# A change to a kernel

A Trainium2 kernel in raw Bass. Each change is traced through the code before it is run; then its result is given, and at the end why.

## The inputs

From the reference program:

~~~python
D_MODEL = 1024
BATCH = 1
SEQ = 512
DEPTH = 2
DEC_BATCH = 8
DEC_SEQ = 1
PAST_LEN = 2048
PAGE_SIZE = 128
EPS = 1e-6
N_SUB = 3
MACARON_W = 0.5
D_FF = 2816
HG_HEADS = 8
HG_KEY = 128
HG_VAL = 128
HG_WIDTH = HG_HEADS * HG_VAL
HG_CHUNK = 64
SSM_HEADS = 16
SSM_HEAD_DIM = 64
SSM_INNER = SSM_HEADS * SSM_HEAD_DIM
SSM_GROUPS = 4
SSM_STATE = 128
SSM_CONV = 4
SSM_CONV_CH = SSM_INNER + 2 * SSM_GROUPS * SSM_STATE
SSM_CHUNK = 64
AB_SIZES = (HG_HEADS * HG_KEY, HG_HEADS * HG_KEY, HG_WIDTH, HG_WIDTH, SSM_INNER, SSM_CONV_CH, SSM_HEADS)
AB_IN = sum(AB_SIZES)
AB_OUT = HG_WIDTH + SSM_INNER
MLA_HEADS = 16
MLA_Q_RANK = 512
MLA_KV_RANK = 256
MLA_NOPE = 128
MLA_ROPE = 64
MLA_V = 128
MLA_SCALE = (MLA_NOPE + MLA_ROPE) ** -0.5
ROPE_THETA = 10000.0
Q_BLOCK = 128
kernel_name = "hgrn2_ssd_mla_macaron_adaln_step"
F32 = jnp.float32
~~~

The reference program's inputs, by name, type and shape:

~~~text
x_prompt: float32 [1, 512, 1024]
x_sample: float32 [8, 1, 1024]
c_prompt: float32 [1, 1024]
c_sample: float32 [8, 1024]
state_hgrn: float32 [8, 8, 128, 128]
state_ssm: float32 [8, 16, 128, 64]
state_conv: float32 [8, 3, 2048]
cache_ckv: float32 [160, 128, 256]
cache_kpe: float32 [160, 128, 64]
page_table: int32 [8, 16]
ada_w: float32 [2, 1024, 9216]
ada_b: float32 [2, 9216]
norm_pre: float32 [2, 3, 1024]
norm_post: float32 [2, 3, 1024]
ffn_wg: float32 [2, 2, 1024, 2816]
ffn_wu: float32 [2, 2, 1024, 2816]
ffn_wd: float32 [2, 2, 2816, 1024]
w_in_ab: float32 [1024, 7184]
w_out_ab: float32 [2048, 1024]
hg_lb_logits: float32 [3, 1024]
hg_norm: float32 [1024]
ssm_conv_w: float32 [4, 2048]
ssm_conv_b: float32 [2048]
ssm_dt_bias: float32 [16]
ssm_a_log: float32 [16]
ssm_d: float32 [16]
ssm_norm: float32 [1024]
mla_w_dq: float32 [1024, 512]
mla_g_q: float32 [512]
mla_w_uq: float32 [512, 3072]
mla_w_dkv: float32 [1024, 320]
mla_g_kv: float32 [256]
mla_w_uk: float32 [256, 16, 128]
mla_w_uv: float32 [256, 16, 128]
mla_w_o: float32 [2048, 1024]
~~~

## The kernel

This version passes the check below. Parts that the changes do not touch are left out, as marked.

~~~python
from contextlib import ExitStack
import numpy as np
import concourse.bass as bass
from concourse import mybir
F32 = mybir.dt.float32
F32R = mybir.dt.float32r
BF16 = mybir.dt.bfloat16
I32 = mybir.dt.int32
ALU = mybir.AluOpType
ACT = mybir.ActivationFunctionType
AX_X = mybir.AxisListType.X
P = 128
D = 1024
DC = D // P
NP_ = 512
NB = 8
T = NP_ + NB
HT = T // 2
FC = 2816 // P
NSEQ = 1 + NB
NMOD = 3 * DC
EPS = 1e-6
CH = 128
NCH = NP_ // CH
LEVELS = (64, 32, 16, 8, 4, 2, 1)
HG = 8
SG_ = 4
GH = 4
HD = 64
MH = 16
RC = 2
ROPE = 64
PAGE = 128
NPAGE = 16
PAST = PAGE * NPAGE
QR_ = 32
QUARTERS = P // QR_
PAGE_W = 4 * PAGE + 64
SCALE = float((128 + 64) ** -0.5)
NEG = -1e30
_COLS = {}
_WIDTH = []
for _table, _entries in enumerate((
        (("ident", P), ("ones", P), ("fold", P), ("eps", 1), ("scratch", 1)),
        (("reset", NP_), ("sel", NB * P), ("sel16", 16 * P), ("causal", P), ("neg", P), ("cos", T), ("sin", T),
         ("perm", P), ("own", NB * NB)))):
    _at = 0
    for _name, _n in _entries:
        _COLS[_name] = (_table, _at, _at + _n)
        _at += _n
    _WIDTH.append(_at)
def constants():
    tables = [np.zeros((P, n), np.float32) for n in _WIDTH]
    def put(name, a):
        t, a0, a1 = _COLS[name]
        tables[t][:a.shape[0], a0:a1] = a.reshape(a.shape[0], a1 - a0)
    r = np.arange(P)
    put("ident", np.eye(P))
# ... lines 59 to 66 stand in the diff
    put("sel16", sel16)
    put("causal", (r[:, None] <= r[None, :]).astype(np.float32))
    put("neg", np.where(r[None, :] <= r[:, None], 0.0, NEG))
    half = ROPE // 2
    inv = (10000.0 ** (-np.arange(half, dtype=np.float32) / half)).astype(np.float32)
    pos = np.concatenate([np.arange(NP_), np.full(NB, PAST)]).astype(np.float32)
    ang = (inv[:, None] * pos[None]).astype(np.float32)
    put("cos", np.tile(np.cos(ang), (4, 1)))
    put("sin", np.concatenate([-np.sin(ang), np.sin(ang)] * 2))
    perm = np.zeros((P, P))
    perm[(r // ROPE) * ROPE + (r + half) % ROPE, r] = 1
    put("perm", perm)
    put("fold", (r[:, None] % QR_ == r[None, :] % QR_).astype(np.float32))
    own = np.full((QR_, NB, NB), NEG)
    own[:, np.arange(NB), np.arange(NB)] = 0
    put("own", own)
    masks = np.zeros((P, len(LEVELS), QR_), np.int32)
    s, u = r[:, None], r[:, None] // QR_ * QR_ + r[None, 0:QR_]
    for n, m in enumerate(LEVELS):
        masks[:, n] = (s // (2 * m) == u // (2 * m)) & ((s // m) % 2 == 0) & ((u // m) % 2 == 1)
    return tables[0], tables[1], masks
FFN0_DONE, HGRN_DONE, FFN3_DONE = 2, 4, 9
WS = 24
LOADS = {}
def _plan():
    LOADS["mod"] = 0
    n = NMOD // 3
    for layer in range(2):
        for sub in range(3):
            s = layer * 3 + sub
            if sub != 1:
                LOADS["up", s] = n
                n += FC
            elif layer == 0:
                LOADS["hgrn"] = n
                n += 2 * HG
                LOADS["ssm"] = n
                n += 2 * SG_
            else:
                LOADS["latent"] = n
                n += 3
                LOADS["pairs"] = n
                n += MH // 2
                LOADS["heads"] = n
                n += MH // 2
                LOADS["uv"] = n
                n += 2
            LOADS["down", s] = n
            n += DC
    return n
_plan()
def build_program(nc, A, O):
    ctx = ExitStack()
    with ctx:
# ... lines 121 to 130 left out
        PS = ctx.enter_context(nc.psum_tensor("PS", [P, 8, 512], F32))
        CT = sb("consts", [P, _WIDTH[0]])
# ... lines 133 to 137 left out
        R = sb("inv_rms", [P, T])
# ... lines 139 to 141 left out
        CS = sb("silu_c", [P, DC, QR_])
# ... lines 143 to 148 left out
        HGRN_END = 18304
        PARTS, (WH, WB, WL_, SILU), (CT2, MSK) = shared(
            "weight_parts", _WIDTH[1] + len(LEVELS) * P,
            [("w_hi", [P, 2, DC * P], F32R), ("w_bf", [P, 2, DC * P], BF16), ("w_rest", [P, 2, DC * P], BF16),
             ("gate", [P, 2, T], F32)],
            [("mixer_consts", [P, _WIDTH[1]], F32), ("level_masks", [P, len(LEVELS), QR_], I32)])
        BIG, (GH_, GB, GL, MST), (_, OCH, OCB, SQ), (_, GHH, _, GHB, GHL, GWL) = shared(
            "arena", 23600,
            [("gu_hi", [P, FC, T], F32R), ("gu_bf", [P, FC, T], BF16), ("gu_rest", [P, FC, T], BF16),
             ("mod_space", [P, 3 * P + 2 * DC * NSEQ], F32)],
            [("heads", [P, 2 * DC, T], F32), ("heads_hi", [P, 2 * DC, T], F32R), ("heads_bf", [P, 2 * DC, T], BF16),
             ("squares", [P, 2, T], F32)],
            [("hgrn_heads", [P, DC, T], F32), ("hgrn_in_hi", [P, DC, T], F32R),
             ("hgrn_space", [P, HGRN_END - 2 * DC * T], F32), ("hgrn_in_bf", [P, DC, T], BF16),
             ("hgrn_in_rest", [P, DC, T], BF16), ("hgrn_w_rest", [P, 2, DC * P], BF16)])
        def const(name, rows=P):
            table, a0, a1 = _COLS[name]
            return (CT, CT2)[table][0:rows, a0:a1]
        IDENT, ONES = const("ident"), const("ones")
        class Arena:
            def __init__(self, t, start=0):
                self.t, self.at = t, start
            def take(self, *shape, rows=P):
                n = int(np.prod(shape))
                ap = self.t[0:rows, self.at:self.at + n]
                self.at += n
                assert self.at <= self.t.shape[1], self.at
                if len(shape) == 1:
                    return ap
                names = "abcd"[:len(shape)]
                return ap.rearrange(f"p ({' '.join(names)}) -> p {' '.join(names)}",
                                    **{k: v for k, v in zip(names, shape)})
        NORMED = Arena(BIG).take(DC, T)
        ar = Arena(MST)
        MS = ar.take(3 * P)
        CR = ar.take(DC, NSEQ)
        CE = ar.take(DC, NSEQ)
        ar = Arena(BIG)
        OC = ar.take(16, T)
        mix0 = ar.at
        LB = ar.take(3, HG)
        LMX = ar.take(HG)
        HVEC = ar.take(3, HG)
        HP = ar.take(3)
        E2 = ar.take(T)
        QS, KK, FG, GS = ar.take(T), ar.take(T), ar.take(T), ar.take(T)
        E2R = ar.take(T)
        BB = ar.take(NP_)
        KD = ar.take(NP_)
        KDT = ar.take(NCH, P)
# ... lines 199 to 210 stand in the diff
        S0 = ar.take(NB, P)
        VK = ar.take(NB, P)
        assert ar.at <= HGRN_END
        ar = Arena(BIG, mix0)
        CW = ar.take(SG_, 4, 5)
        CWG = ar.take(4, 5)
        DSK = ar.take(SG_, 2)
        SNW = ar.take(SG_, 2)
        DSN = ar.take(4)
        DTW = ar.take(DC, 16)
        SMS = ar.take(4, rows=16)
        DT = ar.take(T, rows=16)
        LA = ar.take(T, rows=16)
        DTT = ar.take(NCH, 16)
        BT = ar.take(NCH, 16)
        DTS = ar.take(16, rows=NB)
        DTG = ar.take(NCH, GH)
        BTG = ar.take(NCH, GH)
        DTSG = ar.take(GH, rows=NB)
        SELG = ar.take(GH, P, rows=16)
        XR = ar.take(4, T)
        DTV, DTE = XR[0:16, 0, :], XR[0:16, 1, :]
        CV = ar.take(4, T)
        STC = ar.take(4, 3, NB)
        GZ = ar.take(2, T)
        XD = ar.take(NCH, GH, HD)
        XW = ar.take(NCH, GH, HD)
        XDS = ar.take(GH * HD, rows=NB)
        BTK = ar.take(NCH, P)
        CBM = ar.take(NCH, P)
        WL = ar.take(GH, NCH)
        EL = ar.take(GH, NCH)
        EA = ar.take(GH, NB)
        SS = ar.take(NCH, GH, HD)
        EV = ar.take(4, T)
        SEG = EV[:, :, 0:NP_]
        yar = Arena(Y.rearrange("p a b -> p (a b)"))
        SM0 = yar.take(NB, GH, HD)
        CEX = yar.take(GH, NP_)
        SUU = CV[:, 0:2, :]
        ar = Arena(BIG, mix0)
        GQ = ar.take(4)
        GKV = ar.take(RC)
        CKV = ar.take(RC, T)
        KPE = ar.take(T)
        QL = ar.take(RC, MH, NB)
        QPS = ar.take(MH, NB, rows=ROPE)
        OL = ar.take(RC, MH, NB)
        CKVS = ar.take(RC, P, rows=NB)
        mla0 = ar.at
# ... lines 261 to 265 left out
        ar = Arena(BIG, mla0)
# ... lines 267 to 280 left out
        QLB = ar.take(RC, QR_)
        QPB = ar.take(2, QR_)
        PTD = ar.take(4, P)
        PTO = ar.take(QR_, rows=NB)
        DST = ar.take(10)
        ROW = ar.take(QR_ + P, rows=1)
        PD = ar.take(4, PAGE)
        PDO = ar.take(NB, rows=QR_)
# ... lines 289 to 292 left out
        war = Arena(WF, 2 * HEAD_W)
        yar = Arena(Y.rearrange("p a b -> p (a b)"))
        aar = Arena(AD)
        car = Arena(PARTS)
        mar = Arena(PARTS, _WIDTH[1])
# ... lines 298 to 336 left out
        h_vf = sem("h_vf")
        h_vt = sem("h_vt")
        h_exp = sem("h_exp")
        h_v = sem("h_v")
# ... lines 341 to 454 left out
        def pair(bank, cols=HT, rows=P):
            return PS[0:rows, bank:bank + 2, 0:cols]
        def two(ap):
            return ap.rearrange("p (a b) -> p a b", a=2)
# ... lines 459 to 512 left out
        def _(sp):
            sp.dma_start(CT[:, :], A["const"]).then_inc(const_in, 16)
# ... lines 515 to 652 left out
        def _(pe):
            fence = fencer(pe)
            pe.sem_inc(w_free, 2)
            def product(bank, weights, moving, rows=P):
                n = len(weights)
                for k in range(n):
                    for hf in range(2):
                        last = pe.matmul(PS[0:rows, bank + hf, 0:HT], weights[k], moving[k][:, hf * HT:(hf + 1) * HT],
# ... lines 661 to 695 left out
            def mod_sums_of(weights):
                for k in range(DC):
                    q = k % QUARTERS
                    last = pe.matmul(PS[q * QR_:(q + 1) * QR_, 4, 0:3 * P], CS[:, k, :],
                                     weights[:, k * 3 * P:(k + 1) * 3 * P], start=(k < 4), stop=(k >= 4))
                last.then_inc(mod_sums, 1)
            def mod_fold(s, i, jj):
                pe.wait_ge(mod_copied, i * 2 + (s * 8 + jj + 1))
                for c in range(3):
                    last = pe.matmul(PS[:, 5, c * NSEQ:(c + 1) * NSEQ], MS[:, c * P:(c + 1) * P],
                                     const("fold")[:, 0:NSEQ], start=True, stop=True)
# ... lines 707 to 759 left out
                def next_sums(i, jj):
                    pe.wait_ge(ada_arrived, i * 32 + (16 * (8 * s + jj + 1)))
                    mod_sums_of(AD)
                def step(i, jj, before=None, after_up=False):
                    if after_up:
                        pe.wait_ge(gu_taken, FFN_OF[s] * FC + FC + 1)
                    elif s < 5:
                        next_sums(i, jj)
                    pe.wait_ge(y_taken, i * 2 + (s * DC + jj + 1))
                    groups = per_load(stage)
                    for j in range(groups):
                        g, buf = group(stage, i, jj, j)
                        if after_up:
                            pe.wait_ge(gu_ready, FFN_OF[s] * FC + j * DC + tiles_in(stage, j))
                        if after_up and j == 1:
                            pe.wait_ge(gu_taken, FFN_OF[s] * FC + FC + 2)
                            if s < 5:
                                next_sums(i, jj)
                        if before:
                            pe.wait_ge(w_bf_ready, g + 1)
                            pe.wait_ge(w_rest_ready, g + 1)
                            product_by_tile(2 * jj, buf, tiles_in(stage, j), j * DC, *parts, j == 0, j == groups - 1,
                                            lambda k: before(j * DC + k)).then_inc(part_done, 1)
                        else:
                            product_by_pass(g, 2 * jj, buf, tiles_in(stage, j), j * DC, *parts, j == 0,
                                            j == groups - 1).then_inc(part_done, 1)
                    if s < 5:
                        mod_fold(s + 1, i, jj)
                step(0, 0, heads if mixer else None, not mixer)
                step(0, 1)
                with pe.Fori(1, DC // 2) as i:
                    for jj in range(2):
                        step(i, jj)
                fence()
            def split_product(bank, weights, between):
                half = DC // 2
                for k in range(DC):
                    if k == half:
                        between()
                    for hf in range(2):
                        last = pe.matmul(PS[:, bank + hf, 0:HT], weights[k], H[:, k, hf * HT:(hf + 1) * HT],
                                         start=(k == 0), stop=(k == DC - 1))
                return last
            def hgrn():
                def project(h, c, bank, between=None):
                    product_by_pass(hgrn_group(h, c), bank, c % 2, DC, 0, GHH, GHB, GHL, True, True,
                                    (GWH, GWB, GWL), between).then_inc(part_done, 1)
                def head(h, more):
                    pe.wait_ge(h_done, h + 1)
                    project(h, GATE, 4)
                    project(h, VALUE, 6)
# ... lines 811 to 821 stand in the diff
                        last = pe.transpose(PS[:, 4, c * P:(c + 1) * P], KD[:, c * CH:(c + 1) * CH], IDENT)
                    last.then_inc(h_kt, 1)
                    for n in range(1 + len(LEVELS)):
                        if n >= 1:
                            pe.wait_ge(h_qk, h * 7 + n)
                        pe.wait_ge(h_ptk, h * 8 + (n + 1))
                        lhs, rhs = (KK, QS) if n == 0 else (DL[:, n - 1, :], DL[:, n - 1, :])
                        m = LEVELS[n - 1] if n in (1, 2) else QR_
                        for c in range(NCH):
                            for at in range(0, CH, 2 * m if n in (1, 2) else m):
                                keys = c * CH + at
                                queries = keys + m if n in (1, 2) else keys
                                col = queries if n in (1, 2) else c * QR_
                                last = pe.matmul(PS[at:at + m, n % 2, col:col + m], lhs[:, keys:keys + m],
                                                 rhs[:, queries:queries + m], start=True, stop=True)
                        last.then_inc(h_p, 1)
                        if n == 0:
                            pe.wait_ge(h_kdt, h + 1)
                            for c in range(NCH):
                                last = pe.matmul(PS[:, 5, c * P:(c + 1) * P], KDT[:, c, :], VV[:, c, :],
                                                 start=True, stop=True)
                            last.then_inc(h_u, 1)
                    if more:
                        project(h + 1, FORGET, 2)
                    pe.wait_ge(h_vk, h + 1)
                    pe.wait_ge(h_att, h + 1)
                    pe.wait_ge(h_s, h + 1)
                    for c in range(NCH):
                        cc = slice(c * CH, (c + 1) * CH)
                        last = pe.matmul(PS[:, 6, cc], VV[:, c, :], AT[:, c, :], start=True, stop=(c == 0))
                        if c:
                            last = pe.matmul(PS[:, 6, cc], ST[:, c - 1, :], QI[:, cc], start=False, stop=True)
                    last.then_inc(h_o, 1)
                    pe.wait_ge(s_new, h + 1)
                    for b in range(NB):
                        last = pe.matmul(PS[:, 7, b:b + 1], S0[:, b, :], QS[:, NP_ + b:NP_ + b + 1],
                                         start=True, stop=True)
                    last.then_inc(h_o, 1)
                    def sums():
                        pe.wait_ge(h_sq, h + 1)
                        product(4, [ONES], [SQO]).then_inc(h_ss, 1)
                    if more:
                        project(h + 1, QUERY, 0, sums)
                    else:
                        sums()
                project(0, FORGET, 2)
                project(0, QUERY, 0)
                pe.wait_ge(vec_in, 64)
                with pe.Fori(0, HG - 1) as h:
                    head(h, True)
                head(HG - 1, False)
                fence()
            def ssm():
# ... lines 875 to 877 left out
                product(0, [DTW[:, k, :] for k in range(DC)], rows_of(H, DC), rows=16).then_inc(d_pe, 1)
                product(XBANK[1], tiles(slot, DC, DC), rows_of(H, DC)).then_inc(g_proj, 1)
                pe.wait_ge(d_step, 4)
                for c in range(NCH):
                    pe.transpose(PS[:, 6, c * 16:(c + 1) * 16], DT[:, c * CH:(c + 1) * CH], IDENT[0:16, 0:16])
                    pe.transpose(PS[:, 7, c * 16:(c + 1) * 16], LA[:, c * CH:(c + 1) * CH], IDENT[0:16, 0:16])
                pe.transpose(PS[0:NB, 7, NCH * 16:(NCH + 1) * 16], DT[:, NP_:T], IDENT[0:16, 0:16]).then_inc(d_pe, 1)
                fence()
                def group_of_heads(g, more):
# ... lines 887 to 896 left out
                    for c in range(NCH):
                        for x in range(2):
                            pe.transpose(PS[:, 4 + c // 2, (c % 2) * 256 + x * P:(c % 2) * 256 + (x + 1) * P],
                                         CV[:, x, c * CH:(c + 1) * CH], IDENT)
                        pe.transpose(PS[:, 6, c * P:(c + 1) * P], CV[:, 2, c * CH:(c + 1) * CH], IDENT)
                    for x in range(2):
                        pe.transpose(PS[0:NB, 7, x * P:(x + 1) * P], CV[:, x, NP_:T], IDENT)
# ... lines 904 to 913 left out
                    for c in range(NCH):
                        cc = slice(c * CH, (c + 1) * CH)
# ... lines 916 to 927 left out
                    for b in range(NB):
                        last = pe.matmul(PS[:, b // 2, (b % 2) * 256:(b % 2 + 1) * 256],
                                         const("sel", NB)[:, b * P:(b + 1) * P], XDS, start=True, stop=True)
# ... lines 931 to 933 left out
                    for j in range(GH):
                        lo = (j % 2) * HD
                        for c in range(NCH):
                            cc = slice(c * CH, (c + 1) * CH)
# ... lines 938 to 960 left out
            def mla():
# ... lines 962 to 975 left out
                product(2, [const("perm")], [QR]).then_inc(m_perm, 1)
                pe.wait_ge(m_norm, 2)
                for r in range(RC):
                    last = pe.transpose(PS[0:NB, 4, r * P:(r + 1) * P], CKV[:, r, NP_:T], IDENT)
                last.then_inc(m_perm, 1)
                fence()
                def queries(i, jj):
# ... lines 983 to 991 left out
                    product(4, [const("perm")], [QR]).then_inc(p_perm, 1)
# ... lines 993 to 1030 left out
                def transposes(n, hh):
                    pe.wait_ge(p_pn, n * 8 + hh * 4 + 4)
                    for kb in range(4):
                        for qb in range(kb, 4):
                            last = pe.transpose(PS[:, kb, (qb - kb) * P:(qb - kb + 1) * P],
                                                weights_of(qb)[:, kb * P:(kb + 1) * P], IDENT)
# ... lines 1037 to 1044 left out
                def page_scores(i, jj):
                    pe.wait_ge(b_q, i * 2 + (jj + 1))
                    pe.wait_ge(k_in[jj], i * (16 * NPAGE) + 16 * NPAGE)
                    for quarter in range(4):
                        for part in range(4):
                            for q in range(QUARTERS):
                                page = PAGES[jj][4 * q + quarter]
                                out = PS[q * QR_:(q + 1) * QR_, 6, quarter * PAGE:(quarter + 1) * PAGE]
# ... lines 1053 to 1059 left out
                    own = PS[0:QR_, 7, 256:256 + NB]
# ... lines 1061 to 1063 left out
                def page_mix(i, jj):
                    pe.wait_ge(b_ptc, i * 2 + (jj + 1))
                    pe.wait_ge(b_all, i * 2 + (jj + 1))
                    for j in range(4):
                        for q in range(QUARTERS):
                            pe.matmul(PS[q * QR_:(q + 1) * QR_, 7, 0:RC * P], PTD[:, j, q * QR_:(q + 1) * QR_],
                                      PAGES[jj][4 * q + j][:, 2 * PAGE:4 * PAGE], start=(j == 0),
                                      stop=(j == 3 and q > 0))
                    pe.matmul(PS[0:QR_, 7, 0:RC * P], PTO, CKVS.rearrange("p a b -> p (a b)"),
                              start=False, stop=True).then_inc(b_o, 1)
                def step(n, more):
# ... lines 1075 to 1080 left out
                    pe.matmul(PS[0:1, 7, 264:264 + P], DST[:, 2:3], IDENT, start=True, stop=True).then_inc(b_mt, 1)
                    mixed(n, 0)
                    pe.wait_ge(b_row, n + 1)
                    pe.matmul(PS[:, 7, 392:393], ROW[:, QR_:QR_ + P], ONES[0:1, 0:1], start=True, stop=True)                        .then_inc(b_bc, 1)
                    pe.wait_ge(b_ex, n + 1)
                    for j in range(4):
                        pe.transpose(PS[:, 5, j * P:(j + 1) * P], PD[:, j, :], IDENT)
                    pe.transpose(PS[0:NB, 6, 0:QR_], PDO, IDENT[0:QR_, 0:QR_]).then_inc(b_pt, 1)
# ... lines 1089 to 1096 left out
                    pe.matmul(PS[:, 7, 393:394], const("fold"), DST[:, 6:7], start=True, stop=True).then_inc(b_tot, 1)
# ... lines 1098 to 1101 left out
                    for r in range(RC):
                        last = pe.matmul(PS[:, 7, 432 + r * MH:432 + (r + 1) * MH], OP[:, r * P:(r + 1) * P],
                                         const("fold")[:, 0:MH], start=True, stop=True)
# ... lines 1105 to 1152 left out
        def _(act):
# ... lines 1154 to 1156 left out
            def inv_rms(done, width, bank=0):
                act.activation(two(R[:, :]), pair(bank), ACT.Ln, bias=const("eps"), scale=1.0 / width)
                act.drain()
                act.activation(R[:, :], R[:, :], ACT.Exp, scale=-0.5).then_inc(done, 1)
            def pre_norm(s):
# ... lines 1162 to 1172 left out
                for c in range(DC):
# ... lines 1174 to 1176 left out
                    if s in NORM_OF:
                        act.drain()
                        act.activation(bf[:, c, :], dst[:, c, :], ACT.Copy).then_inc(bf_ready, 1)
# ... lines 1180 to 1185 left out
            def cut_group(g, buf, src, n, hi, bf):
                act.wait_ge(part_done, g + 1)
                act.activation(hi[:, buf, 0:n], src, ACT.Copy).then_inc(w_hi_ready, 1)
                act.activation(bf[:, buf, 0:n], src, ACT.Copy).then_inc(w_bf_ready, 1)
# ... lines 1190 to 1200 left out
            def ffn_up(s, f):
                def finish(i, jj):
                    act.wait_ge(part_done, group(("up", s), i, jj, 1)[0] + 3)
                    act.activation(two(SILU[:, jj, :]), pair(4 * jj), ACT.Silu).then_inc(silu_ready, 1)
                staggered(act, ("up", s), cut_of(("up", s)), finish, cut_next=cut_of(("down", s)))
            def down(s):
                stage, mixer = ("down", s), s % 3 == 1
                def finish(i, jj):
                    act.wait_ge(part_done, group(stage, i, jj, per_load(stage) - 1)[0] + 3)
                    act.activation(two(Y[:, i * 2 + jj, :]), pair(2 * jj), ACT.Copy)
                    squares = SQ[:, jj, :] if mixer else H[:, i * 2 + jj, :]
                    act.activation(two(squares), pair(2 * jj), ACT.Square).then_inc(y_taken, 1)
                if mixer:
                    for c in range(2 * DC):
                        if c % DC == 0:
                            cut_of(stage)(0, 0, c // DC)
                        if c % 2:
                            act.activation(OCH[:, c, :], OC[:, c, :], ACT.Copy).then_inc(oc_hi, 1)
                        act.activation(OCB[:, c, :], OC[:, c, :], ACT.Copy).then_inc(oc_bf, 1)
                staggered(act, stage, cut_of(stage), finish)
                fence()
            def hgrn():
                def cut(h, c, ahead=0):
                    if c in (FORGET, GATE):
                        w_ready(act, LOADS["hgrn"], h, 2 * ahead + HG_TILES[c][0])
                    cut_group(hgrn_group(h, c) + 4 * ahead, c % 2, hgrn_weights(c), DC * P, GWH, GWB)
                def projected(h, c):
                    act.wait_ge(part_done, hgrn_group(h, c) + 3)
                for c in (FORGET, QUERY):
                    cut(0, c)
                act.wait_ge(lb_exp, 1)
                act.activation(LB, LB, ACT.Exp).then_inc(lb_exp, 1)
                def forget_exp(h, ahead=0):
                    act.wait_ge(part_done, hgrn_group(h, FORGET) + (4 * ahead + 3))
                    act.activation(two(E2), pair(2), ACT.Exp, scale=-1.0).then_inc(h_exp, 1)
                def forget_log(h, ahead=0):
                    act.wait_ge(h_f, h + (ahead + 1))
                    act.activation(EB, FG[:, 0:NP_], ACT.Ln).then_inc(h_lf, 1)
                forget_exp(0)
                cut(0, GATE)
                forget_log(0)
                def head(h, more):
                    both_tables()
                    cut(h, VALUE)
                    act.wait_ge(h_d, h * 9 + 1)
                    act.activation(EB, BB, ACT.Exp).then_inc(h_ex, 1)
                    act.wait_ge(h_d, h * 9 + 2)
                    act.activation(KD, KD, ACT.Exp).then_inc(h_ex, 1)
                    for n in range(len(LEVELS)):
                        act.wait_ge(h_d, h * 9 + (3 + n))
                        act.activation(DL[:, n, :], DL[:, n, :], ACT.Exp).then_inc(h_ex, 1)
                    projected(h, QUERY)
                    act.activation(two(QS), pair(0), ACT.Silu).then_inc(h_exp, 1)
# ... lines 1254 to 1263 stand in the diff
                    act.wait_ge(h_kt, h + 1)
                    act.activation(KDT.rearrange("p a b -> p (a b)"), PS[:, 4, :], ACT.Copy).then_inc(h_kdt, 1)
                    if more:
                        both_tables()
                        forget_exp(h, 1)
                        cut(h, GATE, 1)
                    act.wait_ge(h_o, h * 2 + 2)
                    act.activation(SQO[:, 0:NP_], PS[:, 6, :], ACT.Square)
                    act.activation(SQO[:, NP_:T], PS[:, 7, 0:NB], ACT.Square).then_inc(h_sq, 1)
                    if more:
                        forget_log(h, 1)
                    else:
                        both_tables()
                    act.wait_ge(h_ss, h + 1)
                    inv_rms(h_r, P, bank=4)
                with act.Fori(0, HG - 1) as h:
                    head(h, True)
                head(HG - 1, False)
                fence()
            def ssm():
                act.wait_ge(d_step, 1)
                act.activation(DTE, DTE, ACT.Exp, scale=-1.0)
                act.activation(SMS[:, 2:3], SMS[:, 1:2], ACT.Exp).then_inc(d_act, 1)
                act.wait_ge(d_step, 2)
                act.activation(DTE, DTE, ACT.Ln).then_inc(d_act, 1)
                act.wait_ge(d_pe, 2)
                act.activation(DTT.rearrange("p a b -> p (a b)"), PS[:, 6, 0:NCH * 16], ACT.Copy)
                act.activation(BT.rearrange("p a b -> p (a b)"), PS[:, 7, 0:NCH * 16], ACT.Copy)
                act.activation(DTS, PS[0:NB, 7, NCH * 16:(NCH + 1) * 16], ACT.Copy)
                fence()
                with act.Fori(0, SG_) as g:
                    act.wait_ge(st_ok, g + 1)
                    for c in range(4):
                        act.wait_ge(g_proj, g * 6 + (c + 1))
                        if c == 2:
                            act.sem_inc(w_free, 1)
                        act.activation(two(XR[:, c, :]), pair(XBANK[c]), ACT.Copy).then_inc(g_raw, 1)
                    for z in range(2):
                        act.wait_ge(g_proj, g * 6 + (5 + z))
                        if z == 1:
                            act.sem_inc(w_free, 1)
                        act.activation(two(GZ[:, z, :]), pair(ZBANK[z]), ACT.Silu).then_inc(g_z, 1)
                        if z == 0:
                            act.wait_ge(g_conv, g + 1)
                            act.activation(CV.rearrange("p a b -> p (a b)"), CV.rearrange("p a b -> p (a b)"),
                                           ACT.Silu).then_inc(g_x, 1)
                    act.wait_ge(g_tr, g + 1)
                    act.activation(BTK.rearrange("p a b -> p (a b)"), PS[:, 6, :], ACT.Copy).then_inc(g_btk, 1)
                    act.wait_ge(g_xd, g + 1)
                    act.activation(EA.rearrange("p a b -> p (a b)"), PS[:, 7, 256:256 + GH * NB], ACT.Exp)
# ... lines 1314 to 1331 left out
            def mla():
                for c in range(4):
# ... lines 1334 to 1336 left out
                    act.activation(two(CQ[:, c, :]), pair(2 * c), ACT.Copy)
                    act.activation(two(Y[:, 4 + c, :]), pair(2 * c), ACT.Square).then_inc(m_copy, 1)
                for c in range(RC):
                    act.wait_ge(m_proj, 5 + c)
                    act.activation(two(CKV[:, c, :]), pair(2 * c + 2), ACT.Copy)
                    act.activation(two(SQL[:, c, :]), pair(2 * c + 2), ACT.Square).then_inc(m_copy, 1)
                act.wait_ge(m_proj, 7)
                act.sem_inc(w_free, 1)
                act.activation(two(QR), pair(6), ACT.Copy).then_inc(m_copy, 1)
# ... lines 1346 to 1352 left out
                act.activation(CKVS.rearrange("p a b -> p (a b)"), PS[0:NB, 4, 0:RC * P], ACT.Copy)
                fence()
                with act.Fori(0, MH // 4) as i:
                    for jj in range(2):
                        n = i * 2 + jj
                        for c in range(3):
# ... lines 1359 to 1362 left out
                            act.activation(two(dst), pair(QBANK[c]), ACT.Copy).then_inc(p_qc, 1)
                fence()
                def key_piece(i, jj, hh):
                    act.wait_ge(p_kv, i * 8 + (4 * jj + 2 * hh + 1))
                    act.activation(KN[:, hh, :], PS[:, 4, :], ACT.Copy).then_inc(p_kvc, 1)
                def value_piece(i, jj, half):
# ... lines 1369 to 1371 left out
                    act.activation(VT[jj % 2][:, 2 * half:2 * half + 2].rearrange("p a b c -> p (a b c)"), PS[:, 4, :],
                                   ACT.Copy).then_inc(p_kvc, 1)
# ... lines 1374 to 1379 left out
                def transposed(i, jj, hh):
                    act.wait_ge(p_pt, i * 4 + (jj * 2 + hh + 1))
                    for kb in range(4):
                        last = act.activation(keys_of(kb), PS[:, kb, 0:NP_ - kb * P], ACT.Copy)
                    last.then_inc(p_ptc, 1)
                def mixed(i, jj, hh):
                    act.wait_ge(p_o, i * 4 + (jj * 2 + hh + 1))
                    act.activation(OC[:, i * 4 + (jj * 2 + hh), 0:NP_], PS[:, 0, :], ACT.Copy).then_inc(p_oc, 1)
                def step(i, jj, more):
# ... lines 1389 to 1394 left out
                    act.activation(PDO, PDO, ACT.Exp, bias=DST[0:QR_, 3:4], scale=SCALE,
                                   accum_out=DST[0:QR_, 5:6])
# ... lines 1397 to 1401 left out
                    act.activation(PTD.rearrange("p a b -> p (a b)"), PS[:, 5, :], ACT.Copy)
                    act.activation(PTO, PS[0:NB, 6, 0:QR_], ACT.Copy).then_inc(b_ptc, 1)
# ... lines 1404 to 1424 left out
                for n in range(2):
                    act.activation(OC[:, 8 * n:8 * n + 8, NP_:T],
                                   PS[:, n, 0:8 * NB].rearrange("p (a b) -> p a b", a=8), ACT.Copy)
# ... lines 1428 to 1447 left out
        def _(dve):
# ... lines 1449 to 1549 left out
                    for cc in range(c, c + 2):
                        tt(X[:, cc, :], X[:, cc, :], Y[:, cc, :], ALU.add).then_inc(x_ready, 1)
            def ffn_up(s, f):
                def finish(i, jj):
                    n = i * 2 + jj
                    dve.wait_ge(silu_ready, n + (f * FC + 1))
                    gu = SILU[:, jj, :]
                    tt(two(gu), pair(4 * jj + 2), two(gu), ALU.mult).then_inc(gu_taken, 1)
                    dve.drain()
                    dve.tensor_copy(GB[:, n, :], gu)
                    dve.tensor_copy(GH_[:, n, :], gu)
                    dve.drain()
                    tt(GL[:, n, :], gu, GH_[:, n, :].bitcast(F32), ALU.subtract).then_inc(gu_ready, 1)
                staggered(dve, ("up", s), cut_of(("up", s)), finish, cut_next=cut_of(("down", s)))
            def down(s):
                stage = ("down", s)
                def begin(i, jj):
                    if s < 5:
                        mod_copy(s + 1, i, jj)
                def finish(i, jj):
                    if s < 5:
                        mod_bias(s + 1, i, jj)
                    add_squares(s, i, jj)
                clear_sum()
                if s % 3 == 1:
                    for c in range(2 * DC):
                        if c % DC == 0:
                            cut_of(stage)(0, 0, c // DC)
                        if c % 2:
                            dve.wait_ge(oc_hi, s // 3 * DC + c // 2 + 1)
                        else:
                            dve.tensor_copy(OCH[:, c, :], OC[:, c, :])
                            dve.drain()
                        tt(OCL[:, c, :], OC[:, c, :], OCH[:, c, :].bitcast(F32), ALU.subtract).then_inc(oc_rest, 1)
                staggered(dve, stage, cut_of(stage), finish, begin)
                dve.sem_inc(acc_ready, 1)
                fence()
            def sigmoid(e):
                ts(e, e, 1.0, None, ALU.add)
                dve.drain()
                dve.reciprocal(e, e)
                dve.drain()
            def hgrn():
                def cut(h, c, ahead=0):
                    dve.wait_ge(w_hi_ready, hgrn_group(h, c) + (4 * ahead + 1))
                    tt(GWL[:, c % 2, :], hgrn_weights(c), GWH[:, c % 2, :].bitcast(F32), ALU.subtract)\
                        .then_inc(w_rest_ready, 1)
                    if c in (QUERY, VALUE):
                        dve.drain()
                        dve.wait_ge(w_bf_ready, hgrn_group(h, c) + (4 * ahead + 1))
                        dve.sem_inc(w_free, 1)
# ... lines 1601 to 1606 stand in the diff
                tt(LMX, LMX, LB[:, 2, :], ALU.max)
                dve.drain()
                tt(LB, LB, bcast(LMX, 1, 3), ALU.subtract).then_inc(lb_exp, 1)
                dve.wait_ge(lb_exp, 2)
                tt(LMX, LB[:, 0, :], LB[:, 1, :], ALU.add)
                dve.drain()
                tt(LMX, LMX, LB[:, 2, :], ALU.add)
                dve.drain()
                dve.reciprocal(LMX, LMX)
                dve.drain()
                tt(HVEC[:, 0, :], LB[:, 0, :], LMX, ALU.mult)
                dve.drain()
                ts(HVEC[:, 1, :], HVEC[:, 0, :], -1.0, 1.0, ALU.mult, ALU.add)
                dve.drain()
                def forget(h, ahead=0):
                    dve.tensor_copy(HP[:, 0:2], HVEC[:, 0:2, bass.ds(h + ahead, 1)].rearrange("p a b -> p (a b)"))
                    dve.wait_ge(h_exp, h * 3 + (3 * ahead + 1))
                    ts(E2R, E2, 1e30, 1.0, ALU.min, ALU.add)
                    ts(E2, E2, 1e30, None, ALU.min)
                    dve.drain()
                    dve.reciprocal(E2R, E2R)
                    dve.drain()
                    ts(FG, E2R, HP[:, 1:2], HP[:, 0:1], ALU.mult, ALU.add).then_inc(h_f, 1)
                    stt(KK, E2, HP[:, 1:2], E2R, ALU.mult, ALU.mult)
                    cut(h, GATE, ahead)
                    dve.wait_ge(h_lf, h + (ahead + 1))
                    dve.tensor_tensor_scan(BB, const("reset"), EB, 0.0, ALU.mult, ALU.add)
                    dve.drain().then_inc(h_d, 1)
                forget(0)
                def head(h, more):
                    dve.tensor_copy(HP[:, 2:3], HVEC[:, 2, bass.ds(h, 1)])
                    cut(h, VALUE)
                    B4 = BB.rearrange("p (a b) -> p a b", b=CH)
                    tt(KD.rearrange("p (a b) -> p a b", b=CH), B4[:, :, CH - 1:CH].to_broadcast([P, NCH, CH]), B4,
                       ALU.subtract).then_inc(h_d, 1)
                    for n, m in enumerate(LEVELS):
                        b = BB.rearrange("p (a c b) -> p a c b", c=2, b=m)
                        d = DL[:, n, :].rearrange("p (a c b) -> p a c b", c=2, b=m)
                        ref = b[:, :, 0, m - 1:m].to_broadcast([P, NP_ // (2 * m), m])
                        tt(d[:, :, 1, :], b[:, :, 1, :], ref, ALU.subtract)
                        tt(d[:, :, 0, :], ref, b[:, :, 0, :], ALU.subtract).then_inc(h_d, 1)
                    dve.wait_ge(h_exp, h * 3 + 2)
                    dve.wait_ge(h_ex, h * 9 + 1)
                    tt(QI, QS[:, 0:NP_], EB, ALU.mult)
                    dve.wait_ge(h_exp, h * 3 + 3)
                    dve.wait_ge(h_ex, h * 9 + 2)
                    tt(KD, KD, KK[:, 0:NP_], ALU.mult).then_inc(h_kd, 1)
                    for n, m in enumerate(LEVELS):
                        dve.wait_ge(h_ex, h * 9 + (3 + n))
                        d = DL[:, n, :].rearrange("p (a c b) -> p a c b", c=2, b=m)
                        q = QS[:, 0:NP_].rearrange("p (a c b) -> p a c b", c=2, b=m)
# ... lines 1658 to 1663 left out
                    for n in range(1 + len(LEVELS)):
                        dve.wait_ge(h_p, h * 8 + (n + 1))
                        if n in (1, 2):
                            m = LEVELS[n - 1]
# ... lines 1668 to 1673 left out
                        src = PS[:, n % 2, 0:NCH * QR_].rearrange("p (a b) -> p a b", a=NCH)
                        if n == 0:
                            tt(AB, src, bcast(const("fold")[:, 0:QR_], 1, NCH), ALU.mult).then_inc(h_ptk, 1)
# ... lines 1677 to 1680 left out
                    for at in range(0, CH, QR_):
                        dve.tensor_copy(AT[at:at + QR_, :, at:at + QR_], AB[at:at + QR_])
# ... lines 1683 to 1712 left out
            def ssm():
                dve.wait_ge(g_in, 80)
                dve.wait_ge(d_pe, 1)
                ts(two(DTV), pair(0, rows=16), SMS[:, 0:1], None, ALU.add)
# ... lines 1717 to 1728 left out
                dve.tensor_tensor_scan(LA[:, 0:NP_], const("reset", 16), DTV[:, 0:NP_], 0.0, ALU.mult, ALU.add)
# ... lines 1730 to 1733 left out
                with dve.Fori(0, SG_) as g:
# ... lines 1735 to 1740 left out
                    dve.tensor_copy(SELG.rearrange("p a b -> p (a b)"), const("sel16", 16)[:, bass.ds(g * (GH * P), GH * P)])
# ... lines 1742 to 1762 left out
                    tt(CBM, PS[:, 6, :].rearrange("p (a b) -> p a b", a=NCH), bcast(const("causal"), 1, NCH), ALU.mult)
# ... lines 1764 to 1768 left out
                    for j in range(GH):
                        for c in range(NCH):
                            cc = slice(c * CH, (c + 1) * CH)
# ... lines 1772 to 1814 left out
            def mla():
# ... lines 1816 to 1843 left out
                def row_max(n, hh, qb):
                    dve.wait_ge(p_sc, n * 8 + (hh * 4 + 4 - qb))
                    s = PS[:, qb, 0:(qb + 1) * P]
                    tt(s[:, qb * P:], s[:, qb * P:], const("neg"), ALU.add)
# ... lines 1848 to 1868 left out
                def own_max(b):
                    dve.wait_ge(b_sc, b + 1)
                    tt(PDO, PS[0:QR_, 7, 256:256 + NB], const("own", QR_)[:, bass.ds(b * NB, NB)], ALU.add)
                    dve.reduce_max(DST[:, 0:1], PS[:, 6, :], AX_X)
                    dve.drain()
                    dve.reduce_max(DST[0:QR_, 1:2], PDO, AX_X)
# ... lines 1875 to 1879 left out
                def common_max(b):
                    dve.wait_ge(b_mt, b + 1)
                    dve.reduce_max(ROW[:, 0:QR_], PS[0:1, 7, 264:264 + P].rearrange("p (a b) -> p b a", a=QUARTERS), AX_X)
                    dve.drain()
                    ts(ROW[:, QR_:QR_ + P].rearrange("p (a b) -> p a b", a=QUARTERS),
                       bcast(ROW[:, 0:QR_], 1, QUARTERS), -SCALE, None, ALU.mult).then_inc(b_row, 1)
# ... lines 1886 to 1922 left out
            def rotate(dst, bank=2):
                tt(two(TMP), pair(bank), two(const("sin")), ALU.mult)
                tt(dst, QR, const("cos"), ALU.mult)
# ... lines 1926 to 1949 left out
def _lay_out(v):
    cat = np.concatenate
    c = np.ascontiguousarray
    out = {}
    out["const"], out["mixer_const"], out["masks"] = constants()
# ... lines 1955 to 1971 left out
    out["w_hgrn"] = np.stack([cat([q, f], axis=2), cat([i, gate], axis=2)], axis=1).reshape(2 * HG, P, 2 * DC * P)
    out["w_ssm"] = np.stack([cat([xs[0::2], xs[1::2], b], axis=2), cat([cc, z[0::2], z[1::2]], axis=2)],
# ... lines 1974 to 1979 left out
    out["ssm_small"] = np.stack([v["ssm_dt_bias"], v["ssm_a_log"]], axis=1)
# ... lines 1981 to 1988 left out
    out["ssm_d"] = np.repeat(v["ssm_d"], HD).reshape(SG_, 2, P).transpose(2, 0, 1)
# ... lines 1990 to 2017 left out
def kernel(**inputs):
# ... lines 2019 to 2021 left out
    arrays = _lay_out({n: np.asarray(a) for n, a in inputs.items()})
# ... lines 2023 to 2028 left out
    o = {n: np.asarray(r[f"out_{n}"]) for n in _OUTS}
# ... lines 2030 to 2032 left out
    def rows(a):
        a = a.transpose(3, 0, 2, 1)
        return np.concatenate([a[:, :, 0:2].reshape(a.shape[0], -1), a[:, :, 2].reshape(a.shape[0], -1),
                               a[:, :, 3].reshape(a.shape[0], -1)], axis=1)
    conv_s = rows(o["conv_sample"].reshape(SG_, P, 4, 3 * NB)).reshape(3, NB, 2048).transpose(1, 0, 2)
    return (y[None, :NP_], y[NP_:, None],
# ... lines 2039 to 2041 left out
            rows(o["conv_prompt"])[None], conv_s,
            ckv[None, :NP_], ckv[NP_:, None], kpe[None, :NP_], kpe[NP_:, None])
~~~

## The check

Each version is built for the chip and then run in the instruction-level simulator with its race detector on. The run must end, and the outputs must be finite and agree with the reference within bounds. A version can fail by a data race, a semaphore race, a deadlock, NaN or inf, wrong values, a read of memory that it has not written, or a refusal by the build. The simulator fills memory that was never written with NaN and refuses most reads of bytes that still belong to an earlier tile. The race detector takes semaphore waits and drains, with what follows from them, as order. Queue order serves between TensorE's matmuls and transposes, except in the row-tile case below; on another engine it does not order a compute instruction's write after an earlier compute instruction's read, whatever the distance. It also counts as data races, when nothing orders them, two engines on one PSUM bank and 32-partition quadrant, reads included; two matmuls from different row tiles of one tiling mode into one bank and quadrant; and two Pool instructions in which different Q7 cores both read or both write the same 16 partitions, the cores being counted from each operand's start partition. A wait on an engine's compute instruction covers its earlier compute instructions. Most reads of SBUF or PSUM bytes last written under another tensor's name are refused, padding included.

## Change 1, to the kernel above

~~~diff
--- before.py
+++ after.py
@@ -59,8 +59,9 @@
     put("ones", np.ones((P, P)))
     put("eps", np.full((P, 1), EPS))
     put("reset", np.tile((np.arange(NP_) % CH != 0), (P, 1)))
-    sel = np.zeros((NB, NB, P))
-    sel[np.arange(NB), np.arange(NB)] = 1
+    sel = np.zeros((P, NB, P))
+    for q in range(QUARTERS):
+        sel[q * QR_ + np.arange(NB), np.arange(NB)] = 1
     put("sel", sel)
     sel16 = np.zeros((16, 16, P))
     sel16[np.arange(16), np.arange(16)] = 1
@@ -199,12 +200,12 @@
         EB = ar.take(NP_)
         QI = ar.take(NP_)
         VV = ar.take(NCH, P)
-        VS = ar.take(P, rows=NB)
+        VS = Arena(PARTS, _WIDTH[1] + len(LEVELS) * QR_ + NCH * QR_).take(P)
         AT = ar.take(NCH, P)
         AB = Arena(PARTS, _WIDTH[1] + len(LEVELS) * QR_).take(NCH, QR_)
         ST = ar.take(NCH, P)
-        SQO = ar.take(T)
-        VF = SQO
+        VF = ar.take(NP_ + QR_)
+        SQO = VF[:, 0:T]
         assert ar.at <= HGRN_END - 2 * NB * P
         yar = Arena(Y.rearrange("p a b -> p (a b)"))
         DL = yar.take(len(LEVELS), NP_)
@@ -811,11 +812,15 @@
                     pe.wait_ge(h_vf, h + 1)
                     for c in range(NCH):
                         pe.transpose(PS[:, 6, c * P:(c + 1) * P], VF[:, c * CH:(c + 1) * CH], IDENT)
-                    pe.transpose(PS[0:NB, 7, 0:P], VF[:, NP_:T], IDENT).then_inc(h_vt, 1)
+                    for q in range(2):
+                        last = pe.matmul(PS[q * QR_:(q + 1) * QR_, 7, 0:P], VF[:, NP_:NP_ + QR_], IDENT,
+                                         start=True, stop=True)
+                    last.then_inc(h_vt, 1)
                     pe.wait_ge(h_v, h + 1)
-                    for b in range(NB):
+                    for n in range(NB):
+                        b, q = n // 2 + n % 2 * 4, slice(n % 2 * QR_, (n % 2 + 1) * QR_)
                         last = pe.matmul(PS[:, 6 + b // 4, (b % 4) * P:(b % 4 + 1) * P],
-                                         const("sel", NB)[:, b * P:(b + 1) * P], VS, start=True, stop=True)
+                                         const("sel")[q, b * P:(b + 1) * P], VS[q], start=True, stop=True)
                     last.then_inc(h_vb, 1)
                     pe.wait_ge(h_kd, h + 1)
                     for c in range(NCH):
@@ -1254,10 +1259,10 @@
                     projected(h, GATE)
                     act.activation(two(GS), pair(4), ACT.Silu).then_inc(h_exp, 1)
                     projected(h, VALUE)
-                    act.activation(two(VF), pair(6), ACT.Copy).then_inc(h_vf, 1)
+                    act.activation(two(VF[:, 0:T]), pair(6), ACT.Copy).then_inc(h_vf, 1)
                     act.wait_ge(h_vt, h + 1)
                     act.activation(VV.rearrange("p a b -> p (a b)"), PS[:, 6, :], ACT.Copy)
-                    act.activation(VS, PS[0:NB, 7, 0:P], ACT.Copy).then_inc(h_v, 1)
+                    act.activation(VS[0:2 * QR_], PS[0:2 * QR_, 7, 0:P], ACT.Copy).then_inc(h_v, 1)
                     if more:
                         cut(h, FORGET, 1)
                         cut(h, QUERY, 1)
@@ -1601,6 +1606,7 @@
                 for c in (FORGET, QUERY):
                     cut(0, c)
                 dve.memset(AT, 0.0)
+                dve.memset(VF[:, T:NP_ + QR_], 0.0)
                 dve.wait_ge(vec_in, 64)
                 tt(LMX, LB[:, 0, :], LB[:, 1, :], ALU.max)
                 dve.drain()
~~~

### Trace

1. The hunks in order.
- Constants: `sel` grows from 8 rows to 128, with the one-hot block repeated at partitions 0, 32, 64 and 96. Its width `NB * P` is unchanged.
- `VS` moves from `BIG` (8 rows) to `PARTS` (128 rows, 128 columns), after `AB`.
- `VF` becomes 544 columns and `SQO` is its first 520.
- TensorE: the transpose into `PS[0:NB, 7, 0:P]` becomes two matmuls into bank 7, partitions 0:32 and 32:64. `h_vt` rides on the second.
- TensorE: the eight broadcast matmuls into banks 6 and 7 are reordered and take operands from partitions 0:32 or 32:64. `h_vb` rides on the last.
- ScalarE: the `VF` copy is sliced to `0:T`, and the `VS` copy covers 64 partitions.
- VectorE: a new memset of `VF[:, 520:544]`.

2. Does the taller `sel` disturb other readers? `put` writes `a.shape[0]` = 128 rows of 1024 columns. The SSM mixer reads `const("sel", NB)`, rows 0 to 7, which the `q = 0` trip fills as before. Rows 8 to 31 of each quadrant are zero. The SSM reader sees the same numbers.

3. Does `VS` fit in `PARTS`? `_WIDTH[1]` = 512 + 1024 + 2048 + 128 + 128 + 520 + 520 + 128 + 64 = 5072. `PARTS` has 5072 + 7·128 = 5968 columns. The masks end at 5072 + 224 = 5296, `AB` takes 5296:5424, and `VS` takes 5424:5552. It fits and does not overlap `AB`. `mar` also starts at 5072, but its uses lie in lines left out. In `BIG` the arena loses 128 columns and gains 24, so both asserts loosen by 104.

4. Who writes `VS` before it is read, and under which name? ScalarE writes `VS[0:2 * QR_]` through `PARTS`, then increments `h_v`. TensorE reads `VS[0:32]` and `VS[32:64]` through `PARTS` after `pe.wait_ge(h_v, h + 1)`. The read covers only written rows. Columns 5424:5552 lie inside `SILU`: `WH` takes 0:2048, `WB` 2048:3072, `WL_` 3072:4096, `SILU` 4096:5136. That sum ends at 5136, so the suspicion of an overlap is wrong and `VS` lies beyond `SILU`. For the next head, the write of `VS` follows `act.wait_ge(h_vt, h + 2)`, an increment on a later TensorE matmul, which covers the earlier reads of head `h`.

5. Who writes `VF[:, 512:544]`? Columns 512:520 come from the ScalarE copy, which increments `h_vf`. Columns 520:544 come from the memset on VectorE. Is the memset ordered before TensorE's read? For head 0 TensorE runs `project(h, VALUE, 6)`, whose `product_by_pass` is left out. A printed chain exists as well. After the memset VectorE increments `lb_exp`, ScalarE executes `act.wait_ge(lb_exp, 1)`, later increments `h_vf`, and TensorE waits on `h_vf`. A wait on an engine's compute instruction covers its earlier compute instructions, so the memset is ordered. `SQO` writes stop at column 520, so the zeros survive all eight heads.

6. The two new matmuls into bank 7. The stationary operand is `VF[:, 512:544]`, K = 128 and M = 32, and the moving operand is `IDENT`, N = 128. The output row j is column 512 + j of `VF`: rows 0 to 7 hold the sample values and rows 8 to 31 hold zeros. Both matmuls start at operand partition 0, so they share a row tile and differ in column tile, writing quadrants 0 and 1. Each has `start=True` and nothing accumulates. Bank 7 held half of the VALUE projection, and `pe.wait_ge(h_vf, h + 1)` puts ScalarE's read of `pair(6)` first. ScalarE then reads `PS[0:64, 7, 0:128]` after `h_vt`, all of it written. This place is sound.

7. The broadcast loop by hand, with `b = n // 2 + n % 2 * 4`:
- n = 0: b = 0, rows 0:32, bank 6, columns 0:128.
- n = 1: b = 4, rows 32:64, bank 7, columns 0:128.
- n = 2: b = 1, rows 0:32, bank 6, columns 128:256.
- n = 5: b = 6, rows 32:64, bank 7, columns 256:384.
- n = 6: b = 3, rows 0:32, bank 6, columns 384:512.
- n = 7: b = 7, rows 32:64, bank 7, columns 384:512.

Row tile 0 writes only bank 6 and row tile 1 only bank 7, so the two row tiles never meet in a bank. The values are right: `sel[q·32 + b, b, :] = 1` picks row b of the `VS` block, and the other 31 rows multiply zero by finite numbers. Both operands of each matmul start at the same partition, 0 or 32. `h_v` is incremented by the `VS` copy, which follows the `VV` copy, so both ScalarE reads of banks 6 and 7 come first.

8. What does `h_vb` now cover? It rides on n = 7 alone, a matmul of row tile 1 into bank 7. The last write of bank 6 is n = 6, from row tile 0. Before the change all eight matmuls had K = 8 from partition 0, one row tile, and queue order carried the increment over all of them. Now the question is whether a waiter on `h_vb` is ordered after n = 6. The Trainium skill, "TensorE: Matmul & The Clock Gate", states that matmuls start and end in program order, tiled ones included, so one increment on the last tile is sound. The check states that a wait on an engine's compute instruction covers its earlier compute instructions. The exception for row tiles concerns order between two TensorE instructions, not a semaphore wait. The consumer of `h_vb` lies in lines left out, and any wait on it covers n = 0 to 7.

9. TensorE neighbours across row tiles. Row tile 1 now writes `PS[:, 7, 0:128]` at n = 1, over bytes that the matmuls of step 6 wrote. Those carried `h_vt`, ScalarE waited on it and raised `h_v`, and TensorE waited on `h_v`: a semaphore chain orders them. Later, `PS[:, 7, b:b + 1]` is written by full-row matmuls from `S0`, after `pe.wait_ge(s_new, h + 1)`. The increments of `s_new`, `h_vk` and `h_att` are left out. A printed chain orders the write anyway: TensorE waits on `h_kdt`, which ScalarE raises after `act.wait_ge(h_kt, h + 1)`, and `h_kt` rides on a transpose issued after n = 7. The same chain precedes the output matmuls into bank 6. The transposes directly after the loop go to bank 4, which neither row tile wrote.

10. Do other 32-row matmuls share banks 6 or 7? The level products have K = 128 and write banks 0 and 1, and the `KDT` products write bank 5. No second row tile reaches bank 7 in this stretch.

11. Weighing. Space, names, initialisation and values all close on printed lines, and the semaphore counts are unchanged, one increment per head. The riskiest new access is the interleaved writing of banks 6 and 7 from two row tiles. The index line `b, q = n // 2 + n % 2 * 4, ...` closes it by tying each row tile to one bank, and the `h_kt` to `h_kdt` chain orders later writes. The forecast is a pass.

Verdict before the run: it passes the check (chance of passing: 80 in 100).

### Result

The version passed the check. It also gave the right result on a Trainium2 chip.

## Why change 1 passed

A near version failed with a data race:

~~~text
PsumBankConflict: PSUM bank conflict (core 0): PE WRITE(PS) and the earlier PE WRITE(PS) both use PSUM bank 6, partitions 0-31, and nothing orders them: the earlier instruction is PE instruction #3579 and engine PE is only synchronized with PE instructions through #3578. PSUM collision: two Tensor Engine matmuls from different row tiles (stationary operands at SBUF partitions 0 and 64, tiling mode 32x128) write the same PSUM bank quadrant (partitions 0-127 and 0-127) without ordering. The PE array runs different row tiles of one tiling mode concurrently; on trn2 this is NRT error 1004 (PSUM_COLLISION) at 4 or more fp32 columns per matmul and silently wrong sums at 1-2 columns.
[cut]
~~~

From that version to this one:

~~~diff
--- before.py
+++ after.py
@@ -813,5 +813,5 @@
                     for c in range(NCH):
                         pe.transpose(PS[:, 6, c * P:(c + 1) * P], VF[:, c * CH:(c + 1) * CH], IDENT)
-                    for q in range(QUARTERS):
+                    for q in range(2):
                         last = pe.matmul(PS[q * QR_:(q + 1) * QR_, 7, 0:P], VF[:, NP_:NP_ + QR_], IDENT,
                                          start=True, stop=True)
@@ -819,5 +819,5 @@
                     pe.wait_ge(h_v, h + 1)
                     for n in range(NB):
-                        b, q = n // 2 + n % 2 * 4, slice(n % 4 * QR_, (n % 4 + 1) * QR_)
+                        b, q = n // 2 + n % 2 * 4, slice(n % 2 * QR_, (n % 2 + 1) * QR_)
                         last = pe.matmul(PS[:, 6 + b // 4, (b % 4) * P:(b % 4 + 1) * P],
                                          const("sel")[q, b * P:(b + 1) * P], VS[q], start=True, stop=True)
@@ -1263,5 +1263,5 @@
                     act.wait_ge(h_vt, h + 1)
                     act.activation(VV.rearrange("p a b -> p (a b)"), PS[:, 6, :], ACT.Copy)
-                    act.activation(VS, PS[:, 7, 0:P], ACT.Copy).then_inc(h_v, 1)
+                    act.activation(VS[0:2 * QR_], PS[0:2 * QR_, 7, 0:P], ACT.Copy).then_inc(h_v, 1)
                     if more:
                         cut(h, FORGET, 1)
~~~

The weakest place is the broadcast loop, where 32-row matmuls from different row tiles write banks 6 and 7 with no wait between them. The Trainium skill, "PSUM — Partial Sum Buffer", states that different row tiles may not use one bank at once and that software must keep them apart. The message states the same rule.

The bank is `6 + b // 4` with `b = n // 2 + n % 2 * 4`, so even n writes bank 6 and odd n bank 7. The row tile comes from `slice(n % 2 * QR_, (n % 2 + 1) * QR_)`, with the same parity: partitions 0:32 feed only bank 6, and 32:64 only bank 7.

The near version used `n % 4` in that slice. There n = 0 (partitions 0:32, columns 0:128) and n = 2 (partitions 64:96, columns 128:256) both write bank 6, and disjoint columns do not help. This fits the message: bank 6, stationary operands at partitions 0 and 64, mode 32x128. The pair is likely n = 0 as #3579 and n = 2; the message does not name the lines. The near version on a chip: not run. In the kernel before the change all eight matmuls took `const("sel", NB)` from partition 0, a single row tile, so queue order served.

The trace in hindsight. The forecast was right, and step 7 decided it: it ran the loop and tied each row tile to one bank, one of the three lines in which the near version differs, and the one that makes the fault. Step 4 raised an overlap of `VS` with `SILU` and closed it correctly: 4096 + 1040 = 5136, below 5424. Some closings rested on left-out lines: the uses of `mar` in step 3 and the reader behind `h_vb` in step 8. Step 9 named the left-out increments of `s_new`, `h_vk` and `h_att` but closed on the printed `h_kt` to `h_kdt` chain. The pass settles these for the check; that one increment on n = 7 covers n = 6 is the check's own rule.

To carry over. When a change spreads small-K matmuls over several row tiles, list the operand start partition and the PSUM bank for every trip, and check that no bank and quadrant is written from two row tiles of one tiling mode without a semaphore wait or a drain between them.
